# A change to a kernel

A Trainium2 kernel in raw Bass. Each change is traced through the code before it is run; then its result is given, and at the end why.

## The inputs

From the reference program:

~~~python
D_MODEL = 1024
BATCH = 1
SEQ = 1024
DEPTH = 1
POOL_WINDOWS = (2, 4, 8, 16)
N_POOL_GROUPS = len(POOL_WINDOWS)
POOL_WIDTH = D_MODEL
POOL_GROUP = POOL_WIDTH // N_POOL_GROUPS
HEAD_DIM = 64
N_Q_HEADS = D_MODEL // HEAD_DIM
N_KV_HEADS = 2
GQA_GROUP = N_Q_HEADS // N_KV_HEADS
WINDOW = 128
BLOCK = 128
ROPE_DIM = HEAD_DIM // 4
ROPE_THETA = 500000.0
Q_WIDTH = N_Q_HEADS * HEAD_DIM
KV_WIDTH = N_KV_HEADS * HEAD_DIM
D_FF = 2816
CONV_WIDTH = 3
EPS = 1e-6
IN_WIDTH = POOL_WIDTH + Q_WIDTH + 2 * KV_WIDTH + 2 * D_MODEL
DEPTH_2 = 2
CTX_LEN = 256
GRID_W = 64
Q_BLOCK = 128
ROPE_THETA_2 = 10000.0
NORM_EPS = 1e-6
N_MIXERS = 2
GQA_HEADS = 16
GQA_KV_HEADS = 4
GQA_GROUP_2 = GQA_HEADS // GQA_KV_HEADS
GQA_HEAD_DIM = 64
GQA_WIDTH = GQA_HEADS * GQA_HEAD_DIM
GQA_KV_WIDTH = GQA_KV_HEADS * GQA_HEAD_DIM
GQA_IN_COLS = 2 * GQA_KV_WIDTH + 2 * GQA_WIDTH
GQA_CTX_COLS = 2 * GQA_KV_WIDTH
MLA_HEADS = 16
MLA_NOPE = 64
MLA_ROPE = 32
MLA_V = 64
MLA_Q_LORA = 384
def setup_inputs(seed=0):
    out = dict(first_inputs(seed))
    for name, value in second_inputs(seed + 1).items():
        if name != "x":
            out[name + "_2"] = value
    return out
def setup_inputs(seed=0):
    import zlib
    import numpy as np
    out = dict(_drawn_inputs(seed))
    spreads = {}
    factors = {'b_gate': 2.956,
     'q_norm': 8.0,
     'k_norm': 8.0,
     'sinks': 8.0,
     'conv_b': 4.179,
     'ctx_2': 8.0,
     'c_ctx_2': 4.734,
     'l0_b_mod_2': 8.0,
     'l0_norm_2': 8.0,
     'l0_q_norm_2': 8.0,
     'l0_k_norm_2': 8.0,
     'l1_b_mod_2': 8.0,
     'l1_norm_2': 8.0,
     'l1_kv_a_norm_2': 8.0,
     'l1_q_a_norm_2': 8.0,
     'l1_w_q_b_2': 5.495,
     'l1_q_norm_2': 8.0,
     'l1_k_nope_norm_2': 8.0,
     'l1_k_rope_norm_2': 8.0}
    for name, (base, spread) in spreads.items():
        noise = np.random.default_rng([zlib.crc32(name.encode()), seed]).standard_normal(out[name].shape)
        drawn = base * np.exp(spread * noise) if base else spread * noise
        out[name] = __import__('jax').numpy.asarray(drawn.astype(out[name].dtype))
    for name, factor in factors.items():
        out[name] = (out[name] * factor).astype(out[name].dtype)
    return out
~~~

## The kernel

This version passes the check below. Parts that the changes do not touch are left out, as marked.

~~~python
from contextlib import ExitStack
import numpy as np
import concourse.bass as bass
from concourse import mybir
F32 = mybir.dt.float32
R32 = mybir.dt.float32r
I32 = mybir.dt.int32
ALU = mybir.AluOpType
ACT = mybir.ActivationFunctionType
AX = mybir.AxisListType
P = 128
D = 1024
KT = D // P
S = 1024
CTX = 256
N = S + CTX
C = 512
# ... lines 18 to 21 left out
WINDOWS = (2, 4, 8, 16)
PAD = 16
MASKED = -1e30
LN_EXP = "natural_log_exp_and_others"
CHUNKS_X = [(0, C), (C, C)]
CHUNKS_ALL = [(0, C), (C, C), (S, CTX)]
FFN_GROUPS = [(0, 6), (6, 6), (12, 6), (18, 4)]
VEC_PARTS = [
# ... lines 30 to 32 left out
    ("l1_kn_gain", 1), ("l1_kr_gain", 1), ("inv_freq", 1), ("sin_sign", 1),
# ... lines 34 to 36 left out
for _name, _w in VEC_PARTS:
    VEC_AT[_name] = _n
    _n += _w
NVEC = _n
# ... lines 41 to 48 stand in the diff
for _g, (_f0, _nf) in enumerate(FFN_GROUPS):
    PLAN.append((f"up{_g}", "w_up", 2 * _f0, 2 * _nf, 1024, 2))
    PLAN.append((f"down{_g}", "w_down" if _nf == 6 else "w_down_last", 8 * _g if _nf == 6 else 0, 8, _nf * P, 2))
# ... lines 52 to 60 left out
        self.name, self.array, self.first, self.panels, self.cols, upp = spec
        self.units_of = {"kv": [2, 8], "l0_v": [10, 0]}.get(self.name) or [upp] * self.panels
        self.upp = upp
        self.p0, self.u0 = p0, u0
# ... lines 65 to 71 left out
STREAM = {s.name: s for s in STREAMS}
# ... lines 73 to 75 left out
SPLIT_CREDIT = 2
EVAC_CREDIT = 4
def mixed_program(nc, A, out):
    ctx = ExitStack()
    with ctx:
        def sem(name):
            return ctx.enter_context(nc.semaphore(name))
        def dram(name, shape):
            return nc.dram_tensor(name, shape, F32, kind="Internal").ap()
        class Scope:
            def __init__(self):
                self.stack = ExitStack()
            def sb(self, name, shape, dt=F32, side="left"):
                return self.stack.enter_context(nc.sbuf_tensor(name, shape, dt, side=side))
            def close(self):
                self.stack.close()
        base = Scope()
        w_stage = [base.sb(f"w_stage{s}", [P, 1024]) for s in range(2)]
        w_hi = [base.sb(f"w_hi{s}", [P, 1024], R32) for s in range(2)]
        w_lo = [base.sb(f"w_lo{s}", [P, 1024], R32) for s in range(2)]
# ... lines 96 to 103 left out
        PB = [ctx.enter_context(nc.psum_tensor(f"PB{b}", [P, C], F32)) for b in range(3)]
        PMX = ctx.enter_context(nc.psum_tensor("PMX", [P, 3 * C], F32))
        PD = [ctx.enter_context(nc.psum_tensor(f"PD{b}", [P, C], F32)) for b in range(2)]
        BANK = [PB[0][:, :], PB[1][:, :], PB[2][:, :], PMX[:, 0:C]]
        SIDE = [PD[0][:, :], PD[1][:, :]]
        def vec(name, k=0, rows=P):
            at = VEC_AT[name] + k
            return VEC[0:rows, at:at + 1]
# ... lines 112 to 116 left out
        w_loaded = [sem(f"w_loaded{s}") for s in range(2)]
        w_hi_done = sem("w_hi_done")
        w_split = sem("w_split")
        units_done = sem("units_done")
        unit_evac = sem("unit_evac")
        phase_end, pe_phase_end = sem("phase_end"), sem("pe_phase_end")
        vec_loaded = sem("vec_loaded")
        x_loaded = [sem(f"x_loaded{h}") for h in range(2)]
        ended = {}
        def end_phase(eng, name, wait=True):
            k = ended[name] = ended.get(name, 0) + 1
            eng.drain().then_inc(pe_phase_end if name == "pe" else phase_end, 1)
            if wait:
                wait_phase(eng, k, name != "pe")
        def wait_phase(eng, k, on_pe=True):
# ... lines 132 to 140 stand in the diff
            return A[st.array][st.first + idx, :, :]
        def load_next(sp, st, i, last):
            for s in range(2):
                nxt, idx = (st.next, s) if last else (st, i * 2 + 2 + s)
                if nxt is None:
                    return
                sp.wait_ge(w_split, idx + (SPLIT_CREDIT + nxt.p0 - 1))
                sp.dma_start(w_stage[s][:, 0:nxt.cols], panel_src(nxt, idx)).then_inc(w_loaded[s], 16)
        def split_panel(pool, st, s, pair, used, idx):
            pool.wait_ge(w_loaded[s], pair * 16 + 16)
            if used is not None:
                pool.wait_ge(units_done, used)
            z = zero[:, 0:1].to_broadcast([P, st.cols])
            pool.tensor_tensor(w_hi[s][:, 0:st.cols], w_stage[s][:, 0:st.cols], z, ALU.add).then_inc(w_hi_done, 1)
            pool.wait_ge(w_hi_done, idx + (st.p0 + 1))
            pool.tensor_tensor(w_lo[s][:, 0:st.cols], w_stage[s][:, 0:st.cols],
                               w_hi[s][:, 0:st.cols].bitcast(F32), ALU.subtract).then_inc(w_split, 1)
        def split_stream(pool, st):
            def body(i, last):
                for s in range(2):
                    if not last:
                        split_panel(pool, st, s, i + (st.p0 // 2 + 1), i * (2 * st.upp) + (st.u0 + (s + 1) * st.upp),
                                    i * 2 + 2 + s)
                    elif st.next is not None:
                        done = st.u0 + sum(st.units_of[:st.panels - 1 + s])
                        split_panel(pool, st.next, s, st.next.p0 // 2, done, s)
            pairs(pool, st.panels // 2, body)
        def ring_sp(sp, st, beside=None):
            def body(i, last):
                if beside is not None:
                    beside(i)
                load_next(sp, st, i, last)
            pairs(sp, st.panels // 2, body)
        def split3(pe, ps, wh, wl, xh, xl, first, last):
            pe.matmul(ps, wh, xh, start=first, stop=False)
            pe.matmul(ps, wh, xl, start=False, stop=False)
# ... lines 177 to 200 stand in the diff
            with dve.Fori(0, st.panels // 2) as i:
                for u in range(U):
                    s, c = divmod(u, len(chunks))
                    o, n = chunks[c]
                    dve.wait_ge(units_done, i * U + (st.u0 + u + 1))
                    x = X[:, bass.ds(i * 2 + s, 1), o:o + n].rearrange("p o n -> p (o n)")
                    ps = BANK[u % banks][:, 0:n]
                    if gate is None:
                        dve.tensor_tensor(x, ps, x, ALU.add).then_inc(unit_evac, 1)
                    else:
                        dve.scalar_tensor_tensor(out=x, in0=ps, scalar=gate(i * 2 + s, c), in1=x, op0=ALU.mult,
                                                 op1=ALU.add).then_inc(unit_evac, 1)
# ... lines 213 to 216 left out
        const_ready = sem("const_ready")
# ... lines 218 to 273 left out
        class Norm:
# ... lines 275 to 285 left out
            def act(self, act, loaded=None):
                kt = self.kt
# ... lines 288 to 326 left out
            def ready(self, pe):
                return lambda c, k: pe.wait_ge(self.lo, self.j0 + c * self.kt + k + 1)
            def dve(self, dve):
                for ci, (o, n) in enumerate(self.chunks):
                    dve.wait_ge(self.rs, 2 * (self.c0 + ci) + 2)
                    def low(k):
                        j = ci * self.kt + k
                        dve.wait_ge(self.hi, self.j0 + j + 1)
                        dve.scalar_tensor_tensor(out=self.HL[:, k, o:o + n], in0=self.T[j % 2][:, 0:n],
                                                 scalar=self.shift(k, ci), in1=self.HH[:, k, o:o + n].bitcast(F32),
                                                 op0=ALU.add, op1=ALU.subtract).then_inc(self.lo, 1)
                    for k in range(self.kt):
# ... lines 339 to 341 left out
                        dve.scalar_tensor_tensor(out=self.T[j % 2][:, 0:n], in0=self.src[:, self.first + k, o:o + n],
                                                 scalar=self.gain(k, ci), in1=self.RS[ci % 2][:, 0:n],
                                                 op0=ALU.mult, op1=ALU.mult).then_inc(self.t, 1)
                        if k:
                            low(k - 1)
                    low(self.kt - 1)
        mix1 = Scope()
        MIX = mix1.sb("MIX", [P, KT, S])
# ... lines 350 to 363 stand in the diff
        pool_win = sem("pool_window")
        pool_res = sem("pool_result")
        pool_hi, pool_lo = sem("pool_hi_done"), sem("pool_lo_done")
# ... lines 367 to 413 stand in the diff
            dve.wait_ge(pool_pad, 3)
            dve.wait_ge(corr_loaded, 16)
# ... lines 416 to 423 stand in the diff
                    lo += step
                    dve.tensor_tensor(dst[:, lo:], src[:, lo:], src[:, lo - step:PAD + S - step], ALU.add)\
                       .then_inc(pool_win, 1)
# ... lines 427 to 429 left out
                dve.tensor_tensor(src[:, PAD:2 * PAD], src[:, PAD:2 * PAD], CORR[:, g * PAD:(g + 1) * PAD], ALU.mult)\
                   .then_inc(pool_win, 1)
                w_count += 1
                dve.wait_ge(pool_win, w_count)
                res = SB if src is SA else SA
# ... lines 435 to 441 stand in the diff
            def __init__(self, name, scope):
                def two(what, dt=F32):
                    return [scope.sb(f"{name}_{what}{b}", [P, C], dt) for b in range(2)]
                self.ZG, self.SQ, self.RS = two("zg"), two("sq"), two("rs")
                self.QH, self.QL = two("qh", R32), two("ql", R32)
                self.ZS, self.T1 = scope.sb(f"{name}_zs", [P, C]), scope.sb(f"{name}_t1", [P, C])
        head_sems = [sem(f"heads_{x}") for x in ("squares", "mean", "rsqrt", "link", "split", "stored0", "stored1")]
        heads_before = [0, 0]
        class Heads:
            def __init__(self, units, bufs, rows, dim, gain, sums, tables, mask):
# ... lines 452 to 454 left out
                (self.sq, self.mean, self.rs, self.link, self.split, *self.stored) = head_sems
# ... lines 456 to 469 left out
            def dve_finish(self, dve, evac, j, b, o, n, pair):
# ... lines 471 to 473 left out
                def link(ins):
                    step[0] += 1
                    ins.then_inc(self.link, 1)
                    dve.wait_ge(self.link, j * self.links + (self.l0 + step[0]))
# ... lines 478 to 507 left out
        def body_units(st, chunks, per_panel=1):
            return [(s, m, c, o, n) for s in range(2) for m in range(per_panel) for c, (o, n) in enumerate(chunks)]
        def lagged(eng, st, U, begin, finish, finish_first=False):
            begin(0, 0)
            def body(i, last):
                for u in range(1, U + 1):
                    if finish_first:
                        finish(i, u - 1)
                    if u < U or not last:
                        begin(i + u // U, u % U)
                    if not finish_first:
                        finish(i, u - 1)
            pairs(eng, st.panels // 2, body)
        def heads_act(act, hd, st, chunks, banks, per_panel=1):
# ... lines 522 to 529 left out
        def heads_dve(dve, hd, st, chunks, per_panel=1):
# ... lines 531 to 533 left out
            def body(i, last):
                for u in range(U):
                    hd.dve_finish(dve, i * U + (EVAC_CREDIT + st.u0 + u + 1), i * U + u, u % 2, units[u][3], units[u][4],
                                  i * (U // 2) + u // 2)
            pairs(dve, st.panels // 2, body)
        def heads_pe(pe, hd, st, chunks, banks, HH, HL, kt=KT, per_panel=1, width=P, ready=None):
            units = body_units(st, chunks, per_panel)
            U = len(units)
            def products(i, u):
# ... lines 543 to 546 left out
                ps = BANK[u % banks][0:width, 0:n]
                for k in range(kt):
# ... lines 549 to 551 left out
                    mm = split3(pe, ps, w_hi[s][:, at:at + width], w_lo[s][:, at:at + width],
# ... lines 553 to 555 left out
        def heads_sp(sp, hd, st, chunks, stores, per_panel=1):
            units = body_units(st, chunks, per_panel)
            U = len(units)
            def body(i, last):
                load_next(sp, st, i, last)
                for u, (s, m, c, o, n) in enumerate(units):
                    rows, hi, lo = stores(i, s, m, o, n)
                    hd.sp_store(sp, i * U + u, u % 2, hi, lo, rows, n)
# ... lines 564 to 567 left out
        class Values:
# ... lines 569 to 575 left out
            def pe(self, pe, st, first, panels, tiles, u_first, HH, HL, kt, banks):
                for j, (s, t) in enumerate(self.units(tiles, panels)):
# ... lines 578 to 581 left out
                    ps = BANK[(u_first + j) % banks][:, 0:self.width]
                    for k in range(kt):
                        w = slice(k * self.width, (k + 1) * self.width)
                        tok = slice(t * P, (t + 1) * P)
                        mm = split3(pe, ps, HH[:, k, tok], HL[:, k, tok], w_hi[slot][:, w], w_lo[slot][:, w],
                                    k == 0, k == kt - 1)
                    mm.then_inc(units_done, 1)
            def act(self, act, st, panels, tiles, u_first, banks):
                for j, _ in enumerate(self.units(tiles, panels)):
                    act.wait_ge(units_done, st.u0 + u_first + j + 1)
                    if j >= 2:
                        act.wait_ge(self.stored[j % 2], 32 * (j // 2))
                    act.activation(self.VH[j % 2][:, :], BANK[(u_first + j) % banks][:, 0:self.width], ACT.Copy).then_inc(self.hi, 1)
            def dve(self, dve, st, panels, tiles, u_first, banks):
                for j, _ in enumerate(self.units(tiles, panels)):
                    dve.wait_ge(self.hi, j + 1)
                    dve.tensor_tensor(self.VL[j % 2][:, :], BANK[(u_first + j) % banks][:, 0:self.width],
                                      self.VH[j % 2][:, :].bitcast(F32), ALU.subtract).then_inc(unit_evac, 1)
            def sp(self, sp, st, panels, tiles, u_first):
                for j, (s, t) in enumerate(self.units(tiles, panels)):
                    sp.wait_ge(unit_evac, EVAC_CREDIT + st.u0 + u_first + j + 1)
                    for d, v in ((vh_d, self.VH), (vl_d, self.VL)):
                        sp.dma_start(d[t, :, s * self.width:(s + 1) * self.width], v[j % 2][:, :].bitcast(F32))\
                          .then_inc(self.stored[j % 2], 16)
# ... lines 606 to 619 stand in the diff
        heads_q1 = Heads(16, hb1, P, 64, vec("q_gain"), blocks[:, :], (COS1, SIN1), MASK1)
        heads_k1 = Heads(2, hb1, P, 64, vec("k_gain"), blocks[:, :], (COS1, SIN1), MASK1)
        values1 = Values("v1", q1, P)
        q1.close()
        rope1.close()
        def rope1_sp(sp):
            sp.dma_start(POS_I[:, :], A["positions"][0, :].partition_broadcast(P)).then_inc(pos_loaded, 16)
        def rope1_dve(dve):
            count = [0]
            def link(ins):
                count[0] += 1
                ins.then_inc(rope_link, 1)
                dve.wait_ge(rope_link, count[0])
            magic = 1.5 * 2.0 ** 23
            two_pi = 2.0 * np.pi
            c1 = 6.28125
            c2 = float(np.float32(np.round((two_pi - c1) * 2.0 ** 20) / 2.0 ** 20))
            c3 = float(np.float32(two_pi - c1 - c2))
            dve.wait_ge(pos_loaded, 16)
            link(dve.tensor_copy(ANG[:, :], POS_I[:, :]))
            link(dve.tensor_scalar(ANG[:, :], ANG[:, :], vec("inv_freq"), None, ALU.mult))
            link(dve.tensor_scalar(TURN[:, :], ANG[:, :], 1.0 / two_pi, magic, ALU.mult, ALU.add))
            link(dve.tensor_scalar(TURN[:, :], TURN[:, :], magic, None, ALU.subtract))
            for c in (c1, c2, c3):
                link(dve.scalar_tensor_tensor(out=ANG[:, :], in0=TURN[:, :], scalar=-c, in1=ANG[:, :],
                                              op0=ALU.mult, op1=ALU.add))
            pi = float(np.nextafter(np.float32(np.pi), np.float32(0)))
            link(dve.tensor_scalar(COS1[:, :], ANG[:, :], two_pi / 4, None, ALU.add))
            link(dve.tensor_scalar(TURN[:, :], COS1[:, :], pi, -two_pi, ALU.is_gt, ALU.mult))
# ... lines 649 to 656 stand in the diff
            act.activation(SIN1[:, :], ANG[:, :], ACT.Sin).then_inc(rope_sin, 1)
        def rows_of(d, first, count, o, n):
            return d[bass.ds(first, count), o:o + n]
        def q1_sp(sp):
            heads_sp(sp, heads_q1, STREAM["q"], CHUNKS_X,
                     lambda i, s, m, o, n: (slice(0, P), rows_of(qh_d, i * 256 + s * P, P, o, n),
                                            rows_of(ql_d, i * 256 + s * P, P, o, n)))
        def kv1_sp(sp):
            st = STREAM["kv"]
# ... lines 666 to 671 left out
        def kv1_pe(pe):
            st = STREAM["kv"]
            pe.wait_ge(w_split, SPLIT_CREDIT + st.p0 + 1)
            for c, (o, n) in enumerate(CHUNKS_X):
                unit_begin(pe, st.u0 + c, 4)
                for k in range(KT):
                    w = slice(k * P, (k + 1) * P)
                    mm = split3(pe, BANK[c], w_hi[0][:, w], w_lo[0][:, w], HH[:, k, o:o + n], HL[:, k, o:o + n],
# ... lines 680 to 699 left out
        B = P
# ... lines 701 to 729 left out
        X = base.sb("X", [P, KT, N], side="right")
# ... lines 731 to 740 left out
        def gate_parts(K):
            g, k = divmod(K, HALF)
            res = []
# ... lines 744 to 808 left out
        def swa_pe(pe):
            def gate(m, k0, k1):
# ... lines 811 to 815 left out
                for k in range(k0, k1):
                    w = slice(k * P, (k + 1) * P)
                    mm = split3(pe, gate_ps[m % 2], w_hi[slot][:, w], w_lo[slot][:, w], HH[:, k, tok], HL[:, k, tok],
# ... lines 819 to 821 left out
            def maxima(K):
# ... lines 823 to 831 left out
                for h in range(2):
                    mx = swa_MX.rearrange("p (h s) -> p h s", h=2)[:, h, 0:m]
                    pe.matmul(mx, swa_Q1[q][:, h, t * B:(t + 1) * B], swa_K1[:, lo_:lo_ + m], start=True, stop=False)
                    mm = pe.matmul(mx, ident[:, :], swa_MQ[:, 2 * B - m:], start=False, stop=True)
# ... lines 836 to 853 left out
            def values(K):
# ... lines 855 to 860 left out
                for x, (kt_, b, at) in enumerate(parts):
                    ph, pl = swa_PH[b % 4][:, :, at:at + B], swa_PL[b % 4][:, :, at:at + B]
                    pe.matmul(o, swa_V1[:, kt_, :], ph, start=(x == 0), stop=False)
                    pe.matmul(o, swa_V1[:, kt_, :], pl, start=False, stop=False)
                    mm = pe.matmul(o, swa_V2[:, kt_, :], ph, start=False, stop=(x == len(parts) - 1))
# ... lines 866 to 872 stand in the diff
            for g in range(2):
                K0 = g * HALF
                if g:
# ... lines 876 to 971 left out
        def swa_pool(pool):
            def panel_hi(j):
                pool.wait_ge(w_loaded[j % 2], (GATES.p0 + j) // 2 * 16 + 16)
                pool.wait_ge(units_done, GATES.u0 + 2 * j - 2)
                pool.tensor_tensor(w_hi[j % 2][:, :], w_stage[j % 2][:, :], zero[:, 0:1].to_broadcast([P, 1024]), ALU.add)\
                    .then_inc(w_hi_done, 1)
            def panel_lo(j):
                pool.wait_ge(w_hi_done, GATES.p0 + j + 1)
                pool.tensor_tensor(w_lo[j % 2][:, :], w_stage[j % 2][:, :], w_hi[j % 2][:, :].bitcast(F32),
                                   ALU.subtract).then_inc(w_split, 1)
            AFTER = {0: 4, 6: 5, 11: 6, 16: 7, 22: 8, 27: 9, 32: 11, 35: 12, 40: 13, 46: 14, 51: 15, 56: 16, 62: 17}
# ... lines 983 to 989 stand in the diff
                    panel_hi(10)
                    panel_lo(10)
                pool.wait_ge(a1["hi"], K + 1)
                pool.tensor_tensor(swa_PL[K % 4][:, :, 0:m], swa_PF[K % 2][:, :, 0:m],
                                   swa_PH[K % 4][:, :, 0:m].bitcast(F32), ALU.subtract).then_inc(a1["lo"], 1)
# ... lines 995 to 998 left out
        def swa_dve(dve):
# ... lines 1000 to 1003 left out
            dve.tensor_scalar(swa_NS[:, :], VEC[:, at:at + HEADS], -8.0, None, ALU.mult).then_inc(a1["const"], 1)
# ... lines 1005 to 1130 left out
        FH = ffn.sb("ffn_hi", [P, KT, S], R32)
        FL = ffn.sb("ffn_lo", [P, KT, S], R32)
        n2 = Scope()
        norm2 = Norm("norm2", n2, CHUNKS_X, lambda k, c: vec("ffn_norm", k), lambda k, c: zero[:, :], FH, FL, X)
# ... lines 1135 to 1140 left out
        conv_pad, conv_step, silu_done, hidden = sem("conv_pad"), sem("conv_step"), sem("silu_done"), sem("hidden")
        CR_CONV, CR_HID = 6, 3
        ffn.close()
        mods.close()
        def mods_beside(dve, m0):
            def beside(i, u):
# ... lines 1147 to 1155 left out
        def out_dve(dve):
# ... lines 1157 to 1159 left out
            add_residual(dve, STREAM["out"], CHUNKS_X, 4, beside=mods_beside(dve, 0))
        def ffn_sp(sp):
            for g in range(len(FFN_GROUPS)):
                ring_sp(sp, STREAM[f"up{g}"])
# ... lines 1164 to 1172 stand in the diff
                st = STREAM[f"up{g}"]
                act.wait_ge(unit_evac, EVAC_CREDIT + st.u0)
                with act.Fori(0, nf) as i:
                    for u in range(4):
                        s, c = divmod(u, 2)
                        act.wait_ge(units_done, i * 4 + (st.u0 + u + 1))
                        if c == 0:
                            act.wait_ge(conv_step, i * 6 + (6 * f0 + 3 * s + 3))
                        act.activation(CU[s][:, 2 + c * C:2 + c * C + C], BANK[u], ACT.Copy).then_inc(unit_evac, 1)
                        if u == 2:
                            act.wait_ge(conv_step, i * 6 + (6 * f0 + CR_CONV + 3))
                            act.activation(CY[0][:, :], CY[0][:, :], ACT.Silu).then_inc(silu_done, 1)
        def ffn_dve(dve):
            for s in range(2):
                dve.memset(CU[s][:, 0:2], 0.0).then_inc(conv_pad, 1)
            dve.sem_inc(conv_step, CR_CONV)
            dve.sem_inc(hidden, CR_HID)
            for g, (f0, nf) in enumerate(FFN_GROUPS):
                st = STREAM[f"up{g}"]
                with dve.Fori(0, nf) as i:
                    for s in range(2):
                        dve.wait_ge(unit_evac, i * 4 + (EVAC_CREDIT + st.u0 + 2 * s + 2))
                        dve.wait_ge(hidden, i * 3 + (3 * f0 + CR_HID))
# ... lines 1196 to 1199 left out
                        dve.tensor_scalar(y, CU[s][:, 2:2 + S], w(2), VEC[:, bass.ds(i + (VEC_AT["conv_b"] + col), 1)],
                                          ALU.mult, ALU.add).then_inc(conv_step, 1)
                        for j in (1, 0):
                            dve.wait_ge(conv_step, i * 6 + (6 * f0 + CR_CONV + 3 * s + 2 - j))
                            dve.scalar_tensor_tensor(out=y, in0=CU[s][:, j:j + S], scalar=w(j), in1=y,
                                                     op0=ALU.mult, op1=ALU.add).then_inc(conv_step, 1)
                    dve.wait_ge(conv_step, i * 6 + (6 * f0 + CR_CONV + 6))
# ... lines 1207 to 1215 left out
        class SiluGates:
# ... lines 1217 to 1233 left out
            def sp(self, sp):
                def body(i, last):
                    load_next(sp, self.st, i, last)
                    for u in range(self.U):
                        s, c = divmod(u, len(self.chunks))
                        o, n = self.chunks[c]
                        sp.wait_ge(unit_evac, i * self.U + (EVAC_CREDIT + self.st.u0 + u + 1))
                        sp.dma_start(gate_d[bass.ds(i * 2 + s, 1), :, o:o + n].rearrange("o p n -> (o p) n"),
                                     self.G[u][:, 0:n]).then_inc(self.stored[u], 16)
# ... lines 1243 to 1251 left out
        class Attention:
# ... lines 1253 to 1295 left out
            def tasks(self, k, last):
                q, kk = divmod(k, self.SB // 2)
                res, n_tile, n_group = [], 0, 0
# ... lines 1299 to 1306 left out
            def run(self, eng, step, finish):
                for k in range(self.LAG):
                    step(0, k, False)
                def body(i, last):
                    for k in range(self.LAG, self.SB + self.LAG):
                        if k < self.SB or not last:
                            step(i + k // self.SB, k % self.SB, last)
                        finish(i, k - self.LAG)
                pairs(eng, HEADS // 2, body)
            def wait_lo(self, eng, i, k):
# ... lines 1317 to 1319 left out
                count = sum(1 for x in range(k + 1) if self.dve_lo(x) == mine)
# ... lines 1321 to 1339 left out
            def sp(self, sp):
# ... lines 1341 to 1347 left out
                def body(i, last):
                    sp.wait_ge(self.pv, i * self.SB + CR_PV2)
                    self.load_kv(sp, 1, kv_row(i, 1))
                    self.load_q(sp, 1, i * 2 + 1)
                    sp.wait_ge(self.fin, i * (2 * self.NC) + CR_FIN2)
                    sp.dma_start(self.G[:, :], gate_d[bass.ds(i, 1), :, 0:self.nq].rearrange("o p n -> (o p) n"))\
                      .then_inc(self.gate_loaded, 16)
                    if not last:
                        sp.wait_ge(self.pv, i * self.SB + (CR_PV2 + self.SB // 2))
                        self.load_kv(sp, 0, kv_row(i + 1, 0))
                        self.load_q(sp, 0, i * 2 + 2)
                pairs(sp, HEADS // 2, body)
            def pe(self, pe):
# ... lines 1361 to 1364 left out
                SB, NC = self.SB, self.NC
                mr = self.dim if self.mla else P
                def maxima(i, q, c, t, tile, first_of_head, head):
# ... lines 1368 to 1371 left out
                    kt = self.keys[c]
                    lo_, hi_ = kt[0] * P, (kt[-1] + 1) * P
                    for s in range(lo_, hi_, C):
                        e = min(s + C, hi_)
                        mm = pe.matmul(PMX[:, s - lo_:e - lo_], self.Q[q][0][0:mr, o:o + P], self.K[q][0][0:mr, s:e],
# ... lines 1377 to 1384 left out
                def scores(i, k):
                    q, c, t, first, _ = self.steps[k]
# ... lines 1387 to 1392 left out
                    K, Q = self.K[q], self.Q[q]
                    if self.mla:
                        pe.matmul(s, K[0][0:97, keys], Q[0][0:97, o:o + n], start=True, stop=False)
                        pe.matmul(s, K[0][0:96, keys], Q[1][:, o:o + n], start=False, stop=False)
                        mm = pe.matmul(s, K[1][:, keys], Q[0][0:96, o:o + n], start=False, stop=True)
                    else:
                        pe.matmul(s, K[0][:, keys], Q[0][:, o:o + n], start=True, stop=False)
                        mm = pe.matmul(s, K[1][:, keys], Q[1][:, o:o + n], start=False, stop=True)
                    mm.then_inc(self.scores, 1)
                def values(i, k):
                    q, c, t, first, last_ = self.steps[k]
# ... lines 1404 to 1423 left out
            def act(self, act):
# ... lines 1425 to 1427 left out
                SB, NC = self.SB, self.NC
# ... lines 1429 to 1464 left out
            def pool(self, pool):
                pool.sem_inc(self.lo_pool, self.n_pool)
                def body(i, last):
                    for k in range(self.SB):
                        if not self.dve_lo(k):
                            self.low(pool, i, k)
                pairs(pool, HEADS // 2, body)
            def dve(self, dve):
                SB, NC, R = self.SB, self.NC, 2 * self.NT
# ... lines 1474 to 1525 left out
        LH = lay0.sb("l0_hi", [P, KT, N], R32)
        LL = lay0.sb("l0_lo", [P, KT, N], R32)
# ... lines 1528 to 1565 left out
        NT = N // P
# ... lines 1567 to 1569 left out
        def l0v_pe(pe):
# ... lines 1571 to 1573 left out
            for t in range(NT):
                unit_begin(pe, st.u0 + t, 4)
                tok = slice(t * P, (t + 1) * P)
                for k in range(KT):
                    w = slice(k % 4 * 256, k % 4 * 256 + 256)
                    mm = split3(pe, BANK[t % 4][:, 0:256], LH[:, k, tok], LL[:, k, tok], w_hi[k // 4][:, w],
# ... lines 1580 to 1597 left out
        def l0out_sp(sp):
            st = STREAM["l0_out"]
            conds_sp(sp, cond_s0)
            def body(i, last):
                mods_sp(sp, i * 2 + 16, mod_w0)
                load_next(sp, st, i, last)
                mods_sp(sp, i * 2 + 17, mod_w0)
# ... lines 1605 to 1608 left out
        def l0out_dve(dve):
            split_l0.dve(dve)
            dve.wait_ge(cond_ready, 4)
            def beside(i, u):
# ... lines 1613 to 1670 left out
        def rotate_kr(dve):
            r = slice(64, 96)
            y, z, h = KRY[r, :], KRS[r, :], KRH[r, 0, :]
            count = [0]
            def link(ins):
                count[0] += 1
                ins.then_inc(kr_link, 1)
                dve.wait_ge(kr_link, count[0])
# ... lines 1679 to 1735 left out
        out_stored = sem("out_stored")
        def l1_gate(n, c):
            return MOD[:, :, 0:1][:, bass.ds(n + 40, 1), :].rearrange("p o n -> p (o n)")
        def store_out(sp):
            st = STREAM["l1_out"]
            def body(i, last):
                load_next(sp, st, i, last)
                for u in range(4):
                    s, c = divmod(u, 2)
                    sp.wait_ge(unit_evac, i * 4 + (EVAC_CREDIT + st.u0 + u + 1))
                    sp.dma_start(out[bass.ds(i * 2 + s, 1), :, c * C:(c + 1) * C].rearrange("o p n -> (o p) n"),
                                 X[:, bass.ds(i * 2 + s, 1), c * C:(c + 1) * C].rearrange("p o n -> p (o n)"))\
                      .then_inc(out_stored, 16)
            pairs(sp, st.panels // 2, body)
            sp.wait_ge(out_stored, 16 * 16)
        block = ctx.enter_context(nc.Block())
# ... lines 1752 to 1764 stand in the diff
            kv1_sp(sp)
            end_phase(sp, "sp")
            swa_sp(sp)
# ... lines 1768 to 1802 left out
            end_phase(sp, "sp")
            store_out(sp)
        @block.scalar
# ... lines 1806 to 1815 stand in the diff
            kv1_act(act)
            end_phase(act, "act")
            swa_act(act)
# ... lines 1819 to 1821 left out
            norm2.act(act)
# ... lines 1823 to 1858 left out
            end_phase(act, "act")
            split_l1.act(act)
        @block.vector
# ... lines 1862 to 1872 stand in the diff
            kv1_dve(dve)
            end_phase(dve, "dve")
            swa_dve(dve)
# ... lines 1876 to 1878 left out
            norm2.dve(dve)
# ... lines 1880 to 1915 left out
            add_residual(dve, STREAM["l1_out"], CHUNKS_X, 4, gate=l1_gate)
        @block.tensor
        def _(pe):
            end_phase(pe, "pe")
# ... lines 1920 to 1926 stand in the diff
            kv1_pe(pe)
            end_phase(pe, "pe", wait=False)
            swa_pe(pe)
            end_phase(pe, "pe")
            split1.pe(pe, STREAM["out"], CHUNKS_X, 4)
            end_phase(pe, "pe")
            norm2.pe(pe)
            end_phase(pe, "pe", wait=False)
# ... lines 1935 to 1937 left out
            end_phase(pe, "pe", wait=False)
            l0q_pe(pe)
            end_phase(pe, "pe", wait=False)
            l0k_pe(pe)
            end_phase(pe, "pe", wait=False)
            l0v_pe(pe)
            end_phase(pe, "pe", wait=False)
# ... lines 1945 to 1953 left out
            end_phase(pe, "pe", wait=False)
            gates1.pe(pe, EH, EL)
            end_phase(pe, "pe", wait=False)
            norm_kv.pe(pe)
            end_phase(pe, "pe", wait=False)
            norm_qa.pe(pe)
            end_phase(pe, "pe", wait=False)
            norm_kr.pe(pe)
            end_phase(pe, "pe", wait=False)
            l1kn_pe(pe)
            end_phase(pe, "pe", wait=False)
            l1v_pe(pe)
            end_phase(pe, "pe", wait=False)
            l1q_pe(pe)
            end_phase(pe, "pe")
            mla.pe(pe)
            end_phase(pe, "pe")
            split_l1.pe(pe, STREAM["l1_out"], CHUNKS_X, 4)
# ... lines 1972 to 1988 stand in the diff
def _panels(w, width, kt=None):
    k, m = w.shape
    return np.ascontiguousarray(w.reshape(k // P, P, m // width, width).transpose(2, 1, 0, 3)).reshape(m // width, P, -1)
# ... lines 1992 to 2100 left out
~~~

## The check

Each version is built for the chip and then run in the instruction-level simulator with its race detector on. The run must end, and the outputs must be finite and agree with the reference within bounds. A version can fail by a data race, a semaphore race, a deadlock, NaN or inf, wrong values, a read of memory that it has not written, or a refusal by the build. The simulator fills memory that was never written with NaN and refuses most reads of bytes that still belong to an earlier tile.

## Change 1, to the kernel above

~~~diff
--- before.py
+++ after.py
@@ -41,8 +41,7 @@
 CONST_AT = {"ident": 0, "ones": 128, "blocks": 256, "mask_t": 384, "mask_q": 384 + 512, "corr": 384 + 512 + 256}
 NCONST = 384 + 512 + 256 + 64
 PLAN = [
-    ("u_a", "w_u", 0, 4, 1024, 2), ("pool_a", "w_pool", 0, 2, 512, 4),
-    ("u_b", "w_u", 4, 4, 1024, 2), ("pool_b", "w_pool", 2, 2, 512, 4),
+    ("u", "w_u", 0, 8, 1024, 2), ("pool", "w_pool", 0, 4, 512, 4),
     ("q", "w_q", 0, 8, 1024, 2), ("kv", "w_kv", 0, 2, 1024, None),
     ("gates", "w_go", 0, 16, 1024, 2), ("out", "w_go", 16, 8, 1024, 2),
 ]
@@ -132,9 +131,11 @@
             eng.wait_ge(phase_end, 3 * k)
             if on_pe:
                 eng.wait_ge(pe_phase_end, k)
-        def pairs(eng, count, body):
-            if count > 1:
-                with eng.Fori(0, count - 1) as i:
+        def pairs(eng, count, body, peel=False):
+            if peel:
+                body(0, False)
+            if count > 1 + peel:
+                with eng.Fori(int(peel), count - 1) as i:
                     body(i, False)
             body(count - 1, True)
         def panel_src(st, idx):
@@ -177,24 +178,54 @@
             return pe.matmul(ps, wl, xh, start=False, stop=last)
         def unit_begin(pe, n, bank_lag):
             pe.wait_ge(unit_evac, n + (EVAC_CREDIT + 1 - bank_lag))
-        def project(pe, st, chunks, HH, HL, banks, kt=KT, ready=None, beside=None):
+        def project(pe, st, chunks, HH, HL, banks, kt=KT, ready=None, beside=None, first=None):
+            def product(s, c, k, bank):
+                o, n = chunks[c]
+                w = slice(k * P, (k + 1) * P)
+                return split3(pe, BANK[bank][:, 0:n], w_hi[s][:, w], w_lo[s][:, w], HH[:, k, o:o + n], HL[:, k, o:o + n],
+                              k == 0, k == kt - 1)
+            def together():
+                for s in range(2):
+                    pe.wait_ge(w_split, SPLIT_CREDIT + st.p0 + s + 1)
+                pe.wait_ge(unit_evac, EVAC_CREDIT + st.u0)
+                for c in range(len(chunks)):
+                    for k in range(kt):
+                        ready(c, k)
+                        mms = [product(s, c, k, s * len(chunks) + c) for s in range(2)]
+                    if c == 0:
+                        mms[1].then_inc(units_done, 1)
+                    else:
+                        mms[0].then_inc(units_done, 1)
+                        mms[1].then_inc(units_done, 2)
+            def last_k_after():
+                for s in range(2):
+                    pe.wait_ge(w_split, SPLIT_CREDIT + st.p0 + s + 1)
+                    for c in range(2):
+                        unit_begin(pe, st.u0 + 2 * s + c, 4)
+                        for k in range(kt - 1):
+                            if s == 0 and c == 0:
+                                ready(c, k)
+                            product(s, c, k, 2 * s + c)
+                ready(0, kt - 1)
+                for u in range(4):
+                    product(u // 2, u % 2, kt - 1, u).then_inc(units_done, 1)
             def body(i, last):
+                if first is not None and isinstance(i, int) and i == 0:
+                    {"together": together, "last_k_after": last_k_after}[first]()
+                    return
                 for s in range(2):
                     pe.wait_ge(w_split, i * 2 + (SPLIT_CREDIT + st.p0 + s + 1))
                     for c, (o, n) in enumerate(chunks):
                         u = s * len(chunks) + c
                         unit_begin(pe, i * st.upp * 2 + (st.u0 + u), banks)
-                        ps = BANK[u % banks][:, 0:n]
                         for k in range(kt):
                             if ready is not None and s == 0:
                                 ready(c, k)
-                            w = slice(k * P, (k + 1) * P)
-                            mm = split3(pe, ps, w_hi[s][:, w], w_lo[s][:, w], HH[:, k, o:o + n], HL[:, k, o:o + n],
-                                        k == 0, k == kt - 1)
+                            mm = product(s, c, k, u % banks)
                         mm.then_inc(units_done, 1)
                 if beside is not None:
                     beside(i)
-            pairs(pe, st.panels // 2, body)
+            pairs(pe, st.panels // 2, body, peel=first is not None)
         def add_residual(dve, st, chunks, banks, gate=None, beside=None):
             U = 2 * len(chunks)
             dve.wait_ge(unit_evac, EVAC_CREDIT + st.u0)
@@ -350,14 +381,20 @@
         h1 = Scope()
         HH = h1.sb("h1_hi", [P, KT, S], R32, "right")
         HL = h1.sb("h1_lo", [P, KT, S], R32, "right")
+        rope1 = Scope()
+        COS1 = rope1.sb("cos1", [P, S])
+        SIN1 = rope1.sb("sin1", [P, S])
         n1 = Scope()
+        POS_I = n1.sb("pos_i", [P, S], I32)
+        ANG, TURN = n1.sb("ang", [P, S]), n1.sb("turn", [P, S])
+        pos_loaded, rope_link, rope_sin = sem("pos_loaded"), sem("rope_link"), sem("rope_sin")
         X0 = n1.sb("X0", [P, KT, S])
         norm1 = Norm("norm1", n1, CHUNKS_X, lambda k, c: vec("attn_norm", k), lambda k, c: zero[:, :], HH, HL, X0)
         n1.close()
         pool_scope = Scope()
         UP, SA, SB = [pool_scope.sb(f"pool_{x}", [P, PAD + S]) for x in ("u", "sa", "sb")]
-        POOLH = pool_scope.sb("pool_hi", [P, 4, S], R32)
-        POOLL = pool_scope.sb("pool_lo", [P, 4, S], R32)
+        POOLH = pool_scope.sb("pool_hi", [P, KT, S], R32)
+        POOLL = pool_scope.sb("pool_lo", [P, KT, S], R32)
         CORR = pool_scope.sb("pool_corr", [P, 4 * PAD])
         corr_loaded = sem("corr_loaded")
         pool_pad = sem("pool_pad")
@@ -367,47 +404,46 @@
         pool_scope.close()
         def pool_sp(sp):
             sp.dma_start(CORR[:, :], A["const"][:, CONST_AT["corr"]:CONST_AT["corr"] + 4 * PAD]).then_inc(corr_loaded, 16)
-            for name in ("u_a", "pool_a", "u_b", "pool_b"):
+            for name in ("u", "pool"):
                 ring_sp(sp, STREAM[name])
         def pool_pe(pe):
-            for half in range(2):
-                st = STREAM["u_" + "ab"[half]]
-                project(pe, st, CHUNKS_X, HH, HL, 4, ready=norm1.ready(pe) if half == 0 else None)
-                st = STREAM["pool_" + "ab"[half]]
-                pe.wait_ge(pool_lo, 4 * half + 4)
-                for s in range(2):
-                    pe.wait_ge(w_split, SPLIT_CREDIT + st.p0 + s + 1)
-                    for m in range(2):
-                        for c, (o, n) in enumerate(CHUNKS_X):
-                            u = s * 4 + m * 2 + c
-                            unit_begin(pe, st.u0 + u, 4)
-                            for k in range(2):
-                                w = slice(k * 256 + m * P, k * 256 + m * P + P)
-                                mm = split3(pe, BANK[u % 4], w_hi[s][:, w], w_lo[s][:, w],
-                                            POOLH[:, 2 * s + k, o:o + n], POOLL[:, 2 * s + k, o:o + n], k == 0, k == 1)
-                            mm.then_inc(units_done, 1)
+            project(pe, STREAM["u"], CHUNKS_X, HH, HL, 4, ready=norm1.ready(pe), first="together")
+            st = STREAM["pool"]
+            for g in range(4):
+                s = g % 2
+                pe.wait_ge(w_split, SPLIT_CREDIT + st.p0 + g + 1)
+                pe.wait_ge(pool_lo, 2 * g + 2)
+                for m in range(2):
+                    for c, (o, n) in enumerate(CHUNKS_X):
+                        u = g * 4 + m * 2 + c
+                        unit_begin(pe, st.u0 + u, 4)
+                        for k in range(2):
+                            w = slice(k * 256 + m * P, k * 256 + m * P + P)
+                            mm = split3(pe, BANK[u % 4], w_hi[s][:, w], w_lo[s][:, w],
+                                        POOLH[:, 2 * g + k, o:o + n], POOLL[:, 2 * g + k, o:o + n], k == 0, k == 1)
+                        mm.then_inc(units_done, 1)
         def pool_act(act):
-            for half in range(2):
-                st = STREAM["u_" + "ab"[half]]
-                for t in range(4):
-                    j = half * 4 + t
-                    if j:
-                        act.wait_ge(pool_res, j)
-                    for c in range(2):
-                        act.wait_ge(units_done, st.u0 + 2 * t + c + 1)
-                        act.activation(UP[:, PAD + c * C:PAD + c * C + C], BANK[(2 * t + c) % 4], ACT.Copy)\
-                           .then_inc(unit_evac, 1)
-                    act.wait_ge(pool_res, j + 1)
-                    if half:
-                        act.wait_ge(units_done, STREAM["pool_a"].u0 + 8)
-                    act.activation(POOLH[:, t, :], (SB if WINDOWS[j // 2] in (2, 8) else SA)[:, PAD:], ACT.Copy)\
-                       .then_inc(pool_hi, 1)
-                st = STREAM["pool_" + "ab"[half]]
-                for u in range(8):
+            st, sp_ = STREAM["u"], STREAM["pool"]
+            def mixed(u):
+                act.wait_ge(units_done, sp_.u0 + u + 1)
+                tile = u // 2
+                act.activation(MIX[:, tile, (u % 2) * C:(u % 2) * C + C], BANK[u % 4], ACT.Copy,
+                               scale=vec("pool_scale", tile)).then_inc(unit_evac, 1)
+            for j in range(8):
+                if j:
+                    act.wait_ge(pool_res, j)
+                for c in range(2):
+                    u = 2 * j + c
                     act.wait_ge(units_done, st.u0 + u + 1)
-                    tile = half * 4 + u // 2
-                    act.activation(MIX[:, tile, (u % 2) * C:(u % 2) * C + C], BANK[u % 4], ACT.Copy,
-                                   scale=vec("pool_scale", tile)).then_inc(unit_evac, 1)
+                    act.activation(UP[:, PAD + c * C:PAD + c * C + C], BANK[u % 4], ACT.Copy).then_inc(unit_evac, 1)
+                if j == 7:
+                    for u in range(4):
+                        mixed(u)
+                act.wait_ge(pool_res, j + 1)
+                act.activation(POOLH[:, j, :], (SB if WINDOWS[j // 2] in (2, 8) else SA)[:, PAD:], ACT.Copy)\
+                   .then_inc(pool_hi, 1)
+            for u in range(4, 16):
+                mixed(u)
         def pool_dve(dve):
             for t in (UP, SA, SB):
                 dve.memset(t[:, 0:PAD], 0.0).then_inc(pool_pad, 1)
@@ -416,8 +452,7 @@
             w_count = 0
             for j in range(8):
                 g = j // 2
-                u0 = STREAM["u_" + "ab"[j // 4]].u0 + 2 * (j % 4) + 2
-                dve.wait_ge(unit_evac, EVAC_CREDIT + u0)
+                dve.wait_ge(unit_evac, EVAC_CREDIT + STREAM["u"].u0 + 2 * j + 2)
                 src, dst, other, lo = UP, SA, SB, 0
                 for d in range(g + 1):
                     step = 1 << d
@@ -435,7 +470,7 @@
                 dve.scalar_tensor_tensor(out=res[:, PAD:], in0=src[:, PAD:], scalar=1.0 / WINDOWS[g], in1=UP[:, PAD:],
                                          op0=ALU.mult, op1=ALU.subtract).then_inc(pool_res, 1)
                 dve.wait_ge(pool_hi, j + 1)
-                dve.tensor_tensor(POOLL[:, j % 4, :], res[:, PAD:], POOLH[:, j % 4, :].bitcast(F32), ALU.subtract)\
+                dve.tensor_tensor(POOLL[:, j, :], res[:, PAD:], POOLH[:, j, :].bitcast(F32), ALU.subtract)\
                    .then_inc(pool_lo, 1)
                 dve.wait_ge(pool_lo, j + 1)
         class HeadBuffers:
@@ -606,14 +641,6 @@
                 n = tiles * panels
                 for b in range(2):
                     sp.wait_ge(self.stored[b], 32 * ((n + 1 - b) // 2))
-        rope1 = Scope()
-        COS1 = rope1.sb("cos1", [P, S])
-        SIN1 = rope1.sb("sin1", [P, S])
-        rope_tmp = Scope()
-        POS_I = rope_tmp.sb("pos_i", [P, S], I32)
-        ANG, TURN = rope_tmp.sb("ang", [P, S]), rope_tmp.sb("turn", [P, S])
-        pos_loaded, rope_link, rope_sin = sem("pos_loaded"), sem("rope_link"), sem("rope_sin")
-        rope_tmp.close()
         q1 = Scope()
         hb1 = HeadBuffers("heads1", q1)
         MASK1 = [(r + 8 if r % 16 < 8 else r - 8) for r in range(32)]
@@ -649,8 +676,10 @@
             link(dve.tensor_tensor(COS1[:, :], COS1[:, :], TURN[:, :], ALU.add))
             link(dve.tensor_scalar(COS1[:, :], COS1[:, :], pi, -pi, ALU.min, ALU.max))
             link(dve.tensor_scalar(ANG[:, :], ANG[:, :], pi, -pi, ALU.min, ALU.max))
+        def rope1_sign(dve):
             dve.wait_ge(rope_sin, 2)
-            link(dve.tensor_scalar(SIN1[:, :], SIN1[:, :], vec("sin_sign"), None, ALU.mult))
+            dve.tensor_scalar(SIN1[:, :], SIN1[:, :], vec("sin_sign"), None, ALU.mult).then_inc(rope_link, 1)
+            dve.wait_ge(rope_link, 13)
         def rope1_act(act):
             act.wait_ge(rope_link, 12)
             act.activation(COS1[:, :], COS1[:, :], ACT.Sin).then_inc(rope_sin, 1)
@@ -866,7 +895,7 @@
                 mm.then_inc(a1["pv"], 1)
             for m in range(2):
                 gate(m, 0, KT)
-            wait_phase(pe, 6)
+            wait_phase(pe, 5)
             gate(2, 0, KT)
             gate(3, 0, KT)
             pe.wait_ge(a1["const"], 6)
@@ -983,7 +1012,7 @@
             for j in (2, 3):
                 panel_hi(j)
                 panel_lo(j)
-            wait_phase(pool, 6)
+            wait_phase(pool, 5)
             for K in range(STEPS):
                 m = 2 * B if K % 8 < 7 else B
                 if K == HALF:
@@ -1164,9 +1193,10 @@
                 ring_sp(sp, STREAM[f"down{g}"], (lambda i: mods_sp(sp, i + (4 * g + 4), mod_w)) if g < MODS_IN else None)
         def ffn_pe(pe):
             for g, (f0, nf) in enumerate(FFN_GROUPS):
-                project(pe, STREAM[f"up{g}"], CHUNKS_X, FH, FL, 4, ready=norm2.ready(pe) if g == 0 else None)
+                project(pe, STREAM[f"up{g}"], CHUNKS_X, FH, FL, 4, ready=norm2.ready(pe) if g == 0 else None,
+                        first="together" if g == 0 else None)
                 project(pe, STREAM[f"down{g}"], CHUNKS_X, HIDH, HIDL, 4, kt=nf,
-                        ready=lambda c, k: pe.wait_ge(hidden, CR_HID + 3 * (f0 + k + 1)))
+                        ready=lambda c, k: pe.wait_ge(hidden, CR_HID + 3 * (f0 + k + 1)), first="last_k_after")
         def ffn_act(act):
             act.wait_ge(conv_pad, 2)
             for g, (f0, nf) in enumerate(FFN_GROUPS):
@@ -1752,13 +1782,12 @@
         @block.sync
         def _(sp):
             setup_sp(sp)
+            rope1_sp(sp)
             end_phase(sp, "sp")
             sp.wait_ge(x_loaded[0], 128)
             sp.wait_ge(x_loaded[1], 16)
             end_phase(sp, "sp")
             pool_sp(sp)
-            end_phase(sp, "sp")
-            rope1_sp(sp)
             end_phase(sp, "sp")
             q1_sp(sp)
             end_phase(sp, "sp")
@@ -1806,10 +1835,9 @@
         def _(act):
             end_phase(act, "act")
             norm1.act(act, lambda c: act.wait_ge(x_loaded[c], (128, 16)[c]))
+            rope1_act(act)
             end_phase(act, "act")
             pool_act(act)
-            end_phase(act, "act")
-            rope1_act(act)
             end_phase(act, "act")
             heads_act(act, heads_q1, STREAM["q"], CHUNKS_X, 4)
             end_phase(act, "act")
@@ -1862,11 +1890,11 @@
         def _(dve):
             setup_dve(dve)
             end_phase(dve, "dve")
+            rope1_dve(dve)
             norm1.dve(dve)
+            rope1_sign(dve)
             end_phase(dve, "dve")
             pool_dve(dve)
-            end_phase(dve, "dve")
-            rope1_dve(dve)
             end_phase(dve, "dve")
             heads_dve(dve, heads_q1, STREAM["q"], CHUNKS_X)
             end_phase(dve, "dve")
@@ -1920,7 +1948,6 @@
             norm1.pe(pe)
             end_phase(pe, "pe", wait=False)
             pool_pe(pe)
-            end_phase(pe, "pe", wait=False)
             end_phase(pe, "pe", wait=False)
             heads_pe(pe, heads_q1, STREAM["q"], CHUNKS_X, 4, HH, HL)
             end_phase(pe, "pe", wait=False)
@@ -1972,17 +1999,17 @@
         @block.gpsimd
         def _(pool):
             setup_pool(pool)
-            for name in ("u_a", "pool_a", "u_b", "pool_b", "q", "kv"):
+            for name in ("u", "pool", "q", "kv"):
                 split_stream(pool, STREAM[name])
-            wait_phase(pool, 6)
+            wait_phase(pool, 5)
             swa_pool(pool)
             for name in ("out", "up0", "down0", "up1", "down1", "up2", "down2", "up3", "down3", "l0_q", "l0_k", "l0_v", "l0_g",):
                 split_stream(pool, STREAM[name])
-            wait_phase(pool, 15)
+            wait_phase(pool, 14)
             gqa.pool(pool)
             for name in ("l0_out", "l1_a", "l1_g", "l1_kn", "l1_v", "l1_q",):
                 split_stream(pool, STREAM[name])
-            wait_phase(pool, 26)
+            wait_phase(pool, 25)
             mla.pool(pool)
             for name in ("l1_out",):
                 split_stream(pool, STREAM[name])
~~~

### Trace

1. The hunks, in order.
 - `PLAN`: u_a, pool_a, u_b, pool_b become `u` (8 panels, 2 units each) and `pool` (4 panels, 4 units each).
 - `pairs`: optional peel of trip 0.
 - `project`: `together` and `last_k_after` for trip 0; banks 0 to 3, `units_done`, `unit_evac`, `w_split`.
 - Scopes: `COS1`/`SIN1` move below `n1`; `POS_I`, `ANG`, `TURN` join `n1`; `POOLH`/`POOLL` grow from 4 to 8 tiles.
 - `pool_sp`, `pool_pe`, `pool_act`, `pool_dve`: one pass over 8 tiles, then the pool products.
 - Rope: its scope block goes; the sign step becomes `rope1_sign`.
 - `wait_phase` 6 to 5 in two places; gpsimd 6, 15, 26 to 5, 14, 25.
 - `ffn_pe`: `together` for up0, `last_k_after` for every down.
 - Engine blocks: rope work moves to phases 1 and 2, and one phase is dropped.

2. Plan numbering. Old panels: 4+2+4+2 = 12; new: 8+4 = 12. Old units: 8+8+8+8 = 32; new: 16+16 = 32. So `u` has p0=0, u0=0; `pool` has p0=8, u0=16; `q` begins at panel 12 and unit 32 as before. Both new p0 values are even, as `st.next.p0 // 2` needs. `w_pool` panels 0 to 3 replace 0,1 and 2,3. Any lookup of the old names in the omitted setup is not visible.

3. `pairs` with peel. For `u`, count = 4: `body(0)`, then `Fori(1, 3)` gives 1 and 2, then `body(3, True)`. For up0 (12 panels): 0, then 1 to 4, then 5. For down (8 panels): 0, 1, 2, 3. The test `isinstance(i, int) and i == 0` catches only the peeled trip, since count is at least 4 whenever `first` is set.

4. `together`, weights and banks. It waits for both panels: `SPLIT_CREDIT + st.p0 + s + 1`. Could panel 1's split need a unit of this same trip? At a stream change, `done = st.u0 + sum(st.units_of[:st.panels - 1 + s])` counts units of the previous stream only, so no cycle arises for up0. For `u` the first two panels come from the omitted setup. The wait `unit_evac >= EVAC_CREDIT + st.u0` says all earlier units have left all four banks.

5. `together`, counts. With c=0, banks 0 and 2 accumulate alternately; each has its own bank, so its start flag clears no other group's bits. The last s=1 product adds 1, after bank 0 is complete. With c=1, banks 1 and 3: the last s=0 product brings the count to 2, the last s=1 product adds 2, giving 4. The Trainium skill's tensor engine page states that matmuls complete in program order, so count 1 means bank 0, 2 means bank 1, and 4 means banks 2 and 3. ACT copying bank 0 meets PE writes in banks 1 and 3 only.

6. Could the next split overwrite `w_hi[0]` too early? `split_panel` for panel 2 waits for u0+2. That comes with the last s=0 matmul, the last reader of slot 0; the s=1 matmuls behind it read slot 1. Panel 3 waits for u0+4. Closed. The increment of 2 sits on an engine instruction; the skill's overview lists compute semaphores as stepping by 1, though the phrasing elsewhere is permissive, and `dve.sem_inc(conv_step, CR_CONV)` adds 6 through another instruction. This remains a small build risk. The receiving waits are all `wait_ge`, so skipping 3 loses nothing.

7. `last_k_after`. For down0, nf=6: k=0..4 into banks 0, 1, 2, 3, with `unit_begin(pe, st.u0 + 2*s + c, 4)` releasing each bank once the up unit in it is evacuated. `ready(c, k)` runs only for unit 0, but later units read the same hidden tiles on the same engine afterwards. Then `ready(0, 5)` covers the last tile and units 0 to 3 finish in order, +1 each. The hidden semaphore is scaled by tile, not by chunk, so c=0 covers both. Slot 0 is last read at unit 1, when the count is u0+2. The wait for panel 1's split depends on up units only. For down3, nf=4, k=0..2 then 3. No printed dependency makes hidden tiles wait for a down unit of the same group. DVE reads bank 0 while PE may write bank 1: separate banks.

8. `pool_act` and `pool_pe`. Trip j=0: units 0, 1 copied to UP; `pool_res >= 1`; `POOLH[:, 0]`. Middle, j=4: `pool_res >= 4` before UP is rewritten; DVE's last read of UP for j=3 is the one that increments `pool_res`. Last, j=7: units 14, 15 copied, then `mixed(0..3)`, before `pool_res >= 8`. Is this a cycle? Pool units 16 to 19 need `pool_lo >= 2` for g=0 and evacuation up to unit 15, already issued. DVE's j=7 needs `unit_evac >= 4+16`, met by unit 15. Both proceed without the later copies, so no deadlock.

9. Pool products, remaining trips. g=1 waits `pool_lo >= 4`; unit 20 needs unit 16 evacuated, which `mixed(0)` gives. Unit 24 needs unit 20, given after `POOLH[:, 7]`. g=2 needs pool panel 2, split when `units_done >= 16+4`. g=3 needs `pool_lo >= 8`. `u = g*4 + m*2 + c` runs 0 to 15, and `u // 2` covers MIX tiles 0 to 7. `POOLH[:, 2*g + k]` reaches tile 7; the removed wait on `pool_a` guarded reuse that no longer exists.

10. Rope. SP issues the position load after setup; `dve.wait_ge(pos_loaded, 16)` guards the read. The chain has 1+1+2+3+1+1+1+2 = 12 links, matching `act.wait_ge(rope_link, 12)`; the sign makes 13. ACT does `norm1.act` first, needing DVE's `norm1.dve`, which does not wait for `rope_sin`; the sign waits only afterwards. No cycle. `inv_freq` is now read at the start of phase 2; the wait on `vec_loaded` stands in omitted setup lines.

11. Lifetimes. `POS_I`, `ANG` and `TURN` share `n1` with `X0`; their last users finish before the phase 2 barrier, and the pool buffers over them are written after it. `COS1` and `SIN1` stay below `pool_scope` and `q1`, and `rope1.close()` comes after `q1.close()`.

12. Phases. SP, ACT, DVE and PE each lose one `end_phase`. KV now ends phase 5, and every printed literal drops by one.

13. Space in the pool phase, bytes per partition: weights 6×4096 = 24576; HH+HL 65536; MIX 32768; rope 8192; UP, SA, SB 3×4160 = 12480; POOLH+POOLL 65536; CORR 256. Sum 209344. The skill's SBUF page gives about 208 KiB usable after a 16 KiB DMA scratch; with that scratch about 3,500 would be left for base tensors whose lines are left out. Ident, ones and blocks at 128 columns each would take 1536, leaving about 2,000, or about 500 columns for VEC and small items. The printed parts suggest a few hundred columns. It is tight and cannot be completed.

14. Forecast. Credits, banks, slots and phases all close. The riskiest new access is the early re-split of `w_hi[0]`, closed by `mms[0].then_inc(units_done, 1)`. The leading danger is a refusal for space, then the increment of 2. A pass is the more likely result.

Verdict before the run: it passes the check (chance of passing: 75 in 100).

### Result

The version passed the check. It also gave the right result on a Trainium2 chip.

## Why change 1 passed

A near version failed with a data race:

~~~text
RaceCondition: Single-core race (core 0)
WRITE(w_hi0) without proper synchronization with prior op READ(w_hi0) which is PE instruction #66, but this WRITE is only synchronized with PE instructions through #64.
Prior Instruction I-11472 :  PE Matmult out=[dt.float32@PB1_set:[[512, 128], [1, 512]]] in=[dt.float32r@h1_lo_set+512:[[8192, 128], [1, 512]], dt.float32r@w_hi0_set:[[1024, 128], [1, 128]]] start_tensor_calc=False stop_tensor_calc=False tile_size=(128, 128) tile_position=(0, 0) 
[cut]
~~~

From that version to this one:

~~~diff
--- before.py
+++ after.py
@@ -193,6 +193,9 @@
                         ready(c, k)
                         mms = [product(s, c, k, s * len(chunks) + c) for s in range(2)]
-                    for mm in mms:
-                        mm.then_inc(units_done, 1)
+                    if c == 0:
+                        mms[1].then_inc(units_done, 1)
+                    else:
+                        mms[0].then_inc(units_done, 1)
+                        mms[1].then_inc(units_done, 2)
             def last_k_after():
                 for s in range(2):
@@ -432,5 +435,5 @@
                 for c in range(2):
                     u = 2 * j + c
-                    act.wait_ge(units_done, st.u0 + ((1, 3, 2, 4)[u] if u < 4 else u + 1))
+                    act.wait_ge(units_done, st.u0 + u + 1)
                     act.activation(UP[:, PAD + c * C:PAD + c * C + C], BANK[u % 4], ACT.Copy).then_inc(unit_evac, 1)
                 if j == 7:
@@ -1200,8 +1203,8 @@
                 st = STREAM[f"up{g}"]
                 act.wait_ge(unit_evac, EVAC_CREDIT + st.u0)
-                def body(i, done):
+                with act.Fori(0, nf) as i:
                     for u in range(4):
                         s, c = divmod(u, 2)
-                        act.wait_ge(units_done, i * 4 + (st.u0 + done[u]))
+                        act.wait_ge(units_done, i * 4 + (st.u0 + u + 1))
                         if c == 0:
                             act.wait_ge(conv_step, i * 6 + (6 * f0 + 3 * s + 3))
@@ -1210,8 +1213,4 @@
                             act.wait_ge(conv_step, i * 6 + (6 * f0 + CR_CONV + 3))
                             act.activation(CY[0][:, :], CY[0][:, :], ACT.Silu).then_inc(silu_done, 1)
-                if g == 0:
-                    body(0, (1, 3, 2, 4))
-                with act.Fori(int(g == 0), nf) as i:
-                    body(i, (1, 2, 3, 4))
         def ffn_dve(dve):
             for s in range(2):
~~~

The easiest place to break is the first trip of `u`, where `together` uses both weight slots at once. The Pool re-splits slot 0 for panel 2 at `units_done >= st.u0 + 2`, from `st.u0 + (s + 1) * st.upp` with `upp` 2. That count must mean that slot 0 is fully read.

In this version `mms[1].then_inc(units_done, 1)` at c=0 gives 1. At c=1, `mms[0].then_inc(units_done, 1)`, on the last matmul that reads slot 0, gives 2. `mms[1].then_inc(units_done, 2)` then gives 4, which frees slot 1. In-order matmul completion is stated by the Trainium skill's tensor engine page.

The near version ran `for mm in mms: mm.then_inc(units_done, 1)`, so c=0 alone reached 2 while chunk 1 still had to read `w_hi[0]`. The message fits: the read is PE instruction #66, out `PB1`, operand `h1_lo_set+512`, which is bank 1, chunk 1, k=0. The write is ordered only through #64. The writer is not named; likely it is the `w_hi[s]` write in `split_panel`.

In the kernel before the change, the order panel 0 chunk 0, panel 0 chunk 1 made count 2 safe. The rule, from the code: a counted wait frees a slot only if its count follows the slot's last read.

The trace in hindsight. The forecast was right. Step 6 decided it: it puts the count u0+2 on "the last s=0 matmul, the last reader of slot 0", exactly where the near version raced; step 5 supplies the counts 1, 2 and 4.

The sums recount: 12 links, 32 units, 209344 bytes. Step 13's space doubt rested on left-out base tensors, and step 6 left open whether an increment of 2 is accepted; the build and run settle both for this kernel. The chip run was right too. Steps 2, 4 and 10 also leaned on left-out setup lines, which the pass bears out.

To carry over. When a loop is reordered so that two weight slots are consumed together, recount what each existing semaphore threshold now means: the count that frees a slot must be reached only by the last matmul that reads it or by a later one.
